# More TensorE measurement rows (half-height row tiles, transposes, half-width column tiles) in the scratch `trial` section that runs before the decoder

A Trainium2 kernel in Tile, reviewed for correctness before it was run.

## The reference

~~~python
import math
import jax, jax.numpy as jnp
from jax import lax
import numpy as np
D_MODEL = 1024
BATCH = 1
SEQ = 512
DEPTH = 2
N_MIXERS = 2
N_GLA_LAYERS = (DEPTH + 1) // 2
N_SB_LAYERS = DEPTH // 2
D_FF = 2816
EPS = 1e-6
GLA_HEADS = 4
GLA_DK = D_MODEL // 2
GLA_DV = D_MODEL
GLA_HK = GLA_DK // GLA_HEADS
GLA_HV = GLA_DV // GLA_HEADS
GLA_GATE_RANK = 16
GLA_GATE_TAU = 16.0
GLA_CHUNK = 64
GLA_IN_COLS = GLA_DK + GLA_DK + GLA_DV + GLA_DV + GLA_GATE_RANK
SB_HEADS = 16
SB_HD = D_MODEL // SB_HEADS
SB_QBLOCK = 128
SB_IN_COLS = 3 * D_MODEL
kernel_name = "hybrid_gla_stickbreaking_macaron"
def rmsnorm(x, g):
    xf = x.astype(jnp.float32)
    y = xf * lax.rsqrt(jnp.mean(xf * xf, axis=-1, keepdims=True) + EPS)
    return (y * g.astype(jnp.float32)).astype(x.dtype)
def swiglu(h, w_gate, w_up, w_down):
    return (jax.nn.silu(h @ w_gate) * (h @ w_up)) @ w_down
def gla_mixer(h, w_in, w_gk2, b_gk, o_norm, w_out):
    B, S, _ = h.shape
    nc = S // GLA_CHUNK
    proj = h @ w_in
    q, k, v, g, gk_lr = jnp.split(
        proj, [GLA_DK, 2 * GLA_DK, 2 * GLA_DK + GLA_DV, 2 * GLA_DK + 2 * GLA_DV], axis=-1)
    log_a = jax.nn.log_sigmoid((gk_lr @ w_gk2 + b_gk).astype(jnp.float32)) / GLA_GATE_TAU
    def to_chunks(t, d):
        return t.astype(jnp.float32).reshape(B, nc, GLA_CHUNK, GLA_HEADS, d).transpose(1, 0, 3, 2, 4)
    qc = to_chunks(q, GLA_HK) * (GLA_HK ** -0.5)
    kc = to_chunks(k, GLA_HK)
    vc = to_chunks(v, GLA_HV)
    bc = jnp.cumsum(to_chunks(log_a, GLA_HK), axis=3)
    causal = jnp.tril(jnp.ones((GLA_CHUNK, GLA_CHUNK), dtype=bool))
    def step(state, inp):
        q_t, k_t, v_t, b_t = inp
        o_inter = jnp.einsum('bhtk,bhkv->bhtv', q_t * jnp.exp(b_t), state)
        diff = b_t[:, :, :, None, :] - b_t[:, :, None, :, :]
        decay = jnp.exp(jnp.where(causal[:, :, None], diff, -jnp.inf))
        scores = jnp.einsum('bhtk,bhtsk,bhsk->bhts', q_t, decay, k_t)
        o_intra = jnp.einsum('bhts,bhsv->bhtv', scores, v_t)
        b_last = b_t[:, :, -1, :]
        k_dec = k_t * jnp.exp(b_last[:, :, None, :] - b_t)
        state = jnp.exp(b_last)[..., None] * state + jnp.einsum('bhsk,bhsv->bhkv', k_dec, v_t)
        return state, o_inter + o_intra
    state0 = jnp.zeros((B, GLA_HEADS, GLA_HK, GLA_HV), jnp.float32)
    _, o = lax.scan(step, state0, (qc, kc, vc, bc))
    o = o.transpose(1, 0, 3, 2, 4).reshape(B, S, GLA_HEADS, GLA_HV)
    o = rmsnorm(o, o_norm).reshape(B, S, GLA_DV)
    o = o.astype(h.dtype) * jax.nn.silu(g)
    return o @ w_out
def sb_mixer(h, w_in, w_out):
    B, S, _ = h.shape
    nb = S // SB_QBLOCK
    q, k, v = jnp.split(h @ w_in, 3, axis=-1)
    def heads(t):
        return t.reshape(B, S, SB_HEADS, SB_HD).transpose(0, 2, 1, 3)
    q, k, v = heads(q), heads(k), heads(v)
    q_blocks = q.reshape(B, SB_HEADS, nb, SB_QBLOCK, SB_HD).transpose(2, 0, 1, 3, 4)
    s_pos = jnp.arange(S)
    scale = 1.0 / math.sqrt(SB_HD)
    def block(args):
        idx, q_blk = args
        z = jnp.einsum('bhtd,bhsd->bhts', q_blk, k).astype(jnp.float32) * scale
        t_pos = idx * SB_QBLOCK + jnp.arange(SB_QBLOCK)
        mask = s_pos[None, :] < t_pos[:, None]
        sp = jnp.where(mask, jax.nn.softplus(z), 0.0)
        rem = lax.cumsum(sp, axis=3, reverse=True) - sp
        weights = jnp.where(mask, jnp.exp(jax.nn.log_sigmoid(z) - rem), 0.0)
        return jnp.einsum('bhts,bhsd->bhtd', weights.astype(v.dtype), v)
    o = lax.map(block, (jnp.arange(nb), q_blocks))
    o = o.transpose(1, 0, 3, 2, 4).reshape(B, S, D_MODEL)
    return o @ w_out
def setup_inputs(seed: int = 0) -> dict:
    key = jax.random.key(seed)
    ks = jax.random.split(key, 24)
    f32 = jnp.float32
    def nrm(k, shape, fan_in, gain=1.0):
        return jax.random.normal(k, shape, f32) * (gain * fan_in ** -0.5)
    def gain(k, shape):
        return 1.0 + 0.02 * jax.random.normal(k, shape, f32)
    return {
        "x": jax.random.normal(ks[0], (BATCH, SEQ, D_MODEL), f32),
        "ffn1_norm": gain(ks[1], (DEPTH, D_MODEL)),
        "ffn1_w_gate": nrm(ks[2], (DEPTH, D_MODEL, D_FF), D_MODEL),
        "ffn1_w_up": nrm(ks[3], (DEPTH, D_MODEL, D_FF), D_MODEL),
        "ffn1_w_down": nrm(ks[4], (DEPTH, D_FF, D_MODEL), D_FF),
        "mix_norm": gain(ks[5], (DEPTH, D_MODEL)),
        "ffn2_norm": gain(ks[6], (DEPTH, D_MODEL)),
        "ffn2_w_gate": nrm(ks[7], (DEPTH, D_MODEL, D_FF), D_MODEL),
        "ffn2_w_up": nrm(ks[8], (DEPTH, D_MODEL, D_FF), D_MODEL),
        "ffn2_w_down": nrm(ks[9], (DEPTH, D_FF, D_MODEL), D_FF),
        "gla_w_in": nrm(ks[10], (N_GLA_LAYERS, D_MODEL, GLA_IN_COLS), D_MODEL),
        "gla_w_gk2": nrm(ks[11], (N_GLA_LAYERS, GLA_GATE_RANK, GLA_DK), GLA_GATE_RANK),
        "gla_b_gk": 0.1 * jax.random.normal(ks[12], (N_GLA_LAYERS, GLA_DK), f32),
        "gla_o_norm": gain(ks[13], (N_GLA_LAYERS, GLA_HV)),
        "gla_w_out": nrm(ks[14], (N_GLA_LAYERS, GLA_DV, D_MODEL), GLA_DV),
        "sb_w_in": nrm(ks[15], (N_SB_LAYERS, D_MODEL, SB_IN_COLS), D_MODEL),
        "sb_w_out": nrm(ks[16], (N_SB_LAYERS, D_MODEL, D_MODEL), D_MODEL),
        "final_norm": gain(ks[17], (D_MODEL,)),
    }
def reference(x, ffn1_norm, ffn1_w_gate, ffn1_w_up, ffn1_w_down, mix_norm,
              ffn2_norm, ffn2_w_gate, ffn2_w_up, ffn2_w_down,
              gla_w_in, gla_w_gk2, gla_b_gk, gla_o_norm, gla_w_out,
              sb_w_in, sb_w_out, final_norm):
    for i in range(DEPTH):
        x = x + 0.5 * swiglu(rmsnorm(x, ffn1_norm[i]), ffn1_w_gate[i], ffn1_w_up[i], ffn1_w_down[i])
        h = rmsnorm(x, mix_norm[i])
        j = i // N_MIXERS
        if i % N_MIXERS == 0:
            y = gla_mixer(h, gla_w_in[j], gla_w_gk2[j], gla_b_gk[j], gla_o_norm[j], gla_w_out[j])
        else:
            y = sb_mixer(h, sb_w_in[j], sb_w_out[j])
        x = x + y.astype(x.dtype)
        x = x + 0.5 * swiglu(rmsnorm(x, ffn2_norm[i]), ffn2_w_gate[i], ffn2_w_up[i], ffn2_w_down[i])
    return rmsnorm(x, final_norm)
_drawn_inputs = setup_inputs
def setup_inputs(seed=0):
    import zlib
    import numpy as np
    out = dict(_drawn_inputs(seed))
    spreads = {}
    factors = {'ffn1_norm': 3.835, 'ffn2_norm': 5.783, 'gla_o_norm': 15.75, 'final_norm': 8.246}
    for name, (base, spread) in spreads.items():
        noise = np.random.default_rng([zlib.crc32(name.encode()), seed]).standard_normal(out[name].shape)
        drawn = base * np.exp(spread * noise) if base else spread * noise
        out[name] = __import__('jax').numpy.asarray(drawn.astype(out[name].dtype))
    for name, factor in factors.items():
        out[name] = (out[name] * factor).astype(out[name].dtype)
    return out
~~~

## The kernel before

This version passed the check below.

Parts that the change does not touch are left out, as marked.

~~~python
from contextlib import ExitStack
import numpy as np
import concourse.bass as bass
import concourse.tile as tile
from concourse import mybir
from concourse.masks import make_identity
from concourse._compat import with_exitstack
F32 = mybir.dt.float32
F32R = mybir.dt.float32r
BF16 = mybir.dt.bfloat16
U8 = mybir.dt.uint8
AF = mybir.ActivationFunctionType
ALU = mybir.AluOpType
PSUM = bass.MemoryType.PSUM
P = 128
T = 512
D = 1024
KD = D // P
FF = 2816
NT = T // P
EPS = 1e-6
LEVELS = (64, 32, 16, 8, 4, 2, 1)
NEG = -1.0e30
def turns(t):
    return t.rearrange("p (two n) -> p n two", two=2)
def flat(ps):
# ... lines 27 to 30 left out
def decoder(ctx: ExitStack, tc: tile.TileContext, a: dict, out: bass.AP):
    nc = tc.nc
    cp = ctx.enter_context(tc.tile_pool(name="cp", bufs=1))
    xp = ctx.enter_context(tc.tile_pool(name="xp", bufs=1))
    np_ = ctx.enter_context(tc.tile_pool(name="np", bufs=8))
    wp = ctx.enter_context(tc.tile_pool(name="wp", bufs=4))
    sp = ctx.enter_context(tc.tile_pool(name="sp", bufs=1))
    pp = ctx.enter_context(tc.tile_pool(name="pp", bufs=1, space=PSUM))
# ... lines 39 to 41 left out
    def psum(name, tag=None):
# ... lines 43 to 45 left out
        return pp.tile([P, T], F32, tag=tag, bufs=banks[tag], name=name)
    ident = cp.tile([P, P], F32, name="ident")
    make_identity(nc, ident)
    gT = cp.tile([P, 51], F32, name="gT")
    nc.vector.memset(gT[:, 50:51], 1.0)
    ones = gT[:, 50:51].to_broadcast([P, P])
    one_r = cp.tile([P, 16], F32R, name="one_r")[:, 0:1]
    ones_r = one_r.to_broadcast([P, P])
    xs = [xp.tile([P, T], F32, name=f"x{k}") for k in range(KD)]
# ... lines 55 to 62 left out
    class Chunk:
        def __init__(self, src, n, m):
            self.src, self.n, self.m, self.t = src, n, m, None
            self.pool = None
            self.few = False
        def load(self):
            if self.t is None:
                if self.pool is not None:
                    self.t = self.pool.tile([P, self.n, self.m], F32, tag="raw0", bufs=4, name="raw0")
                elif self.few:
                    self.t = st["few"].tile([P, self.n, self.m], F32, tag="rawd", bufs=2, name="rawd")
                else:
                    self.t = wp.tile([P, self.n, self.m], F32, tag="raw", bufs=2, name="raw")
# ... lines 76 to 79 left out
    class Entry:
# ... lines 81 to 95 left out
        def parts(self, r, n, m, after):
            few = n * m < 1024
            if few:
                h, l = (
                    st["few"].tile([P, n * m], F32R, tag="v" + t, bufs=1, name="w" + t) for t in "hl"
                )
            else:
                h, l = (wp.tile([P, n * m], F32R, tag="w" + t, bufs=4, name="w" + t) for t in "hl")
# ... lines 104 to 202 left out
    def back(w, r0, nf, hs, scale, nxt, late=0, tags=(None,) * 8):
        for dh in range(2):
            accs = []
            units = []
            for f0 in range(0, nf, 4):
                n = min(4, nf - f0)
                src = w[r0 + f0 * P : r0 + (f0 + n) * P, dh * 512 : dh * 512 + 512]
                ch = Chunk(src.rearrange("(f p) c -> p f c", p=P), n, 512)
                for u in range(0, n, 2):
                    units.append((f0 + u, (ch, (lambda t, u=u: t[:, u : u + 2]), 2, 512)))
# ... lines 213 to 224 left out
            def prod(W, u, kk, m, f, acc=acc):
                wh, wl = W[u]
                s = slice(m * P, (m + 1) * P)
                mm3(acc(m), wh[:, kk, s], wl[:, kk, s], hs[f][0], hs[f][1], f == 0, f == nf - 1)
            if nf == KD and late:
# ... lines 230 to 259 left out
    def down(w, r0, nf, hs, part, nxt, late=0, homes=()):
        nd = KD // nf
        src = w[r0 : r0 + nf * P, part * nd * P : (part + 1) * nd * P]
        ch = Chunk(src.rearrange("(f p) c -> p f c", p=P), nf, nd * P)
        ch.few = True
        def body(W):
            (wh, wl), = W
            acc = []
            def prod(m, fs):
                if m == len(acc):
                    acc.append(psum("ps_d"))
                s = slice(m * P, (m + 1) * P)
                for f in fs:
                    mm3(acc[m], wh[:, f, s], wl[:, f, s], hs[f][0], hs[f][1], f == 0, f == nf - 1)
# ... lines 274 to 276 left out
            for m in range(nd):
# ... lines 278 to 280 left out
                if m < len(homes):
                    d = sp.tile([P, T], F32, tag=homes[m], name="d")
# ... lines 283 to 294 left out
    def seven_down(pool, w, r0, hs, part):
        H = T // 2
# ... lines 297 to 302 left out
        def halves():
            lo, up = (c.load().rearrange("p (c two) d -> p two c d", two=2) for c in (lower, upper))
            return lo[:, 0], lo[:, 1], up[:, 0], up[:, 1]
        def sums_12(_):
            a11, _, a21, a22 = halves()
            s = v["s12"] = pool().tile([P, 4, 256], F32, tag="s", bufs=4, name="s12")
# ... lines 309 to 311 left out
        def sums_34(_):
            a11, a12, a21, _ = halves()
            s = v["s34"] = pool().tile([P, 4, 256], F32, tag="s", bufs=4, name="s34")
# ... lines 315 to 317 left out
        def prod(ps, w, k0, m, b, first):
            for c in range(2):
                bh, bl = (turns(t) for t in hs[c][b])
                wh, wl = (t[:, k0 + c, m * P : (m + 1) * P] for t in w)
                for n, (l_, r_) in enumerate(((wh, bh), (wl, bh), (wh, bl))):
                    st["pe"] = nc.tensor.matmul(
                        ps, l_, r_, start=first and c + n == 0, stop=c == 1 and n == 2, skip_group_check=True
                    ).ins
# ... lines 326 to 328 left out
        def low_34(k0, added):
            t, (h, l) = v["s34"], v["second"].W[0]
            if k0 == 0:
                v["cast"] = True
                for k in (slice(0, 2), slice(2, 4)):
                    with behind(v["copied"]):
                        nc.scalar.copy(h[:, k], t[:, k])
            k = slice(k0, k0 + 2)
            with behind(added):
                nc.vector.tensor_tensor(out=l[:, k], in0=t[:, k], in1=h[:, k].bitcast(F32), op=ALU.subtract)
        def body_1(W):
            a11, s, v["a2"] = W
            ws, zs, qs = [], [], []
            for m in range(2):
                ws.append(psum("ps_w")[:, 0:H])
                prod(ws[m], a11, 0, m, "b11", True)
            for m in range(2):
                zs.append(psum("ps_z")[:, 0:H])
                with ahead():
                    v["copied"] = nc.scalar.copy(zs[m], ws[m]).ins
            yield
            ps = psum("ps_q")
# ... lines 351 to 355 left out
            if v["second"].W is None:
                v["second"].view()
                v["second"].W = [tuple(wp.tile([P, 4, 256], F32R, tag="w" + t, bufs=4, name="w" + t) for t in "hl")]
                low_34(0, added)
            yield
            for m in range(2):
                prod(ws[m], s, 2, m, "t2", False)
                added = add(m, 0, 1, flat(ws[m]))
            if "cast" in v:
                low_34(2, added)
            yield
            for m in range(2):
                prod(zs[m], v["a2"], 0, m, "b21", False)
                add(m, 0, 0, flat(zs[m]))
            v["w"], v["q"] = ws, qs
            yield
        def body_2(W):
            (s,) = W
            ws, qs = v["w"], v["q"]
            u3 = pool().tile([P, 2, H], F32, tag="c", bufs=1, name="u3")
            for m in range(2):
                prod(ws[m], s, 0, m, "t3", False)
                nc.scalar.copy(pair(u3[:, m]), flat(ws[m]))
                add(m, 1, 1, pair(u3[:, m]))
            yield
# ... lines 381 to 385 left out
            for m in range(2):
                prod(ws[m], v["a2"], 2, m, "t4", False)
                add(m, 1, 0, flat(ws[m]))
            yield
        units = [(lower, lambda t: halves()[0], 2, 256), (lower, sums_12, 4, 256), (lower, lambda t: halves()[1::2], 4, 256)]
# ... lines 391 to 395 left out
    def back_tok(w, r0, nf, hs, done):
        units = []
        for dh in range(2):
            src = w[r0 : r0 + nf * P, dh * 512 : dh * 512 + 512]
            ch = Chunk(src.rearrange("(f p) c -> p f c", p=P), nf, 512)
            for u in range(0, nf, 2):
                units.append((ch, (lambda t, u=u: t[:, u : u + 2]), 2, 512))
        def body(W):
            for i in range(NT):
                s = slice(i * P, (i + 1) * P)
                for dh in range(2):
                    cuts = (0, 256, 512) if (i, dh) == (NT - 1, 1) else (0, 512)
                    for c0, c1 in zip(cuts, cuts[1:]):
                        ps = psum("ps_bt")[:, 0 : c1 - c0]
                        c = slice(c0, c1)
                        for f in range(nf):
                            wh, wl = W[dh * (nf // 2) + f // 2]
                            hh, hl = hs[f]
                            mh, ml = turns(wh[:, f % 2, c]), turns(wl[:, f % 2, c])
                            mm(ps, hh[:, s], mh, f == 0, False)
                            mm(ps, hh[:, s], ml, False, False)
# ... lines 417 to 421 left out
    def sumsq(k):
        if k == 0:
            st["ss"] = sp.tile([P, T], F32, tag="ss", name="ss")
            nc.scalar.activation(st["ss"], xs[k], AF.Square)
        else:
            sq = sp.tile([P, T], F32, tag="sq", name="sq")
            nc.scalar.activation(sq, xs[k], AF.Square)
            nc.vector.tensor_tensor(out=st["ss"], in0=st["ss"], in1=sq, op=ALU.add)
    def prep(k, gi):
# ... lines 431 to 433 left out
        h = np_.tile([P, T], F32R, tag="xh", name="xh")
        l = np_.tile([P, T], F32R, tag="xl", name="xl")
# ... lines 436 to 450 left out
    def rstd_1(sums, more):
        y = sp.tile([P, 1], F32, tag="ry", bufs=2, name="ry")
        nc.scalar.activation(y, sums, AF.Sqrt, bias=more)
        v = sp.tile([P, 1], F32, tag="rq", bufs=2, name="rv")
        nc.vector.tensor_tensor(out=v, in0=sums, in1=more, op=ALU.add)
        r = sp.tile([P, 1], F32, tag="r4", bufs=2, name="r1")
# ... lines 457 to 460 left out
    def rstd(sums, n):
        v = sp.tile([P, n], F32, tag="rv", bufs=2, name="rv")
        nc.vector.tensor_scalar(out=v, in0=sums, scalar1=1.0 / D, scalar2=EPS, op0=ALU.mult, op1=ALU.add)
        y = sp.tile([P, n], F32, tag="ry", bufs=2, name="ry")
        st["sqrt"] = nc.scalar.activation(y, v, AF.Sqrt).ins
        nc.vector.reciprocal(y, y)
        q = sp.tile([P, n], F32, tag="rq", bufs=2, name="rq")
# ... lines 468 to 470 left out
        r4 = sp.tile([P, n], F32, tag="r4", bufs=2, name="r4")
        nc.vector.tensor_tensor(out=r4, in0=y, in1=q, op=ALU.mult)
        return r4
    def stats_b(tag=None):
        ps = psum("ps_R", tag)
        dgs = sp.tile([P, T], F32, tag="ss", name="dg")
        for i in range(NT):
            dg = dgs[:, i * P : (i + 1) * P]
            nc.vector.tensor_scalar(
                out=dg, in0=ident, scalar1=st["r4"][:, i : i + 1], scalar2=None, op0=ALU.mult
            )
            nc.tensor.matmul(
                ps[:, i * P : (i + 1) * P], ones, dg, start=i == 0, stop=i == NT - 1, skip_group_check=True
            )
        st["R"] = sp.tile([P, T], F32, tag="sq", name="R")
        nc.vector.tensor_copy(st["R"], ps)
    def sums_wide(pool, after):
        ss = st["ss"]
        h = sp.tile([P, T], F32R, tag="sq", name="sh")
        nc.scalar.copy(h, ss)
        l = pool.tile([P, T], F32R, tag="t", name="sl")
        nc.vector.tensor_tensor(out=l, in0=ss, in1=h.bitcast(F32), op=ALU.subtract)
        st["wide"] = ps = psum("ps_R")
        for r, ins, first in ((h, after[0], True), (l, after[1], False)):
            with tc.high_priority(100), tc.issue_after(ins):
                mm(ps, ones_r, turns(r), first, not first)
    def rstd_wide():
        ps = st["wide"]
        v = sp.tile([P, T], F32, tag="ss", name="v")
# ... lines 500 to 502 left out
        y = st["R"] = sp.tile([P, T], F32, tag="sq", name="R")
# ... lines 504 to 529 left out
    class FFN:
        GROUPS = ((0, 2), (2, 4), (4, 6), (6, 8), (8, 9), (9, 11))
        NORMED, SEVEN, AHEAD = 6, 2, 2
        DOWN_SEVEN = (1, 3)
        SEVEN_UP = (2, 3, 4, 5, 6, 7, 8, 9, 10)
        HOMES = {0: ("d",), 2: ("d",), 4: ("d", "ss", "sq")}
# ... lines 536 to 612 left out
        def seven(self, ch, group=None):
            H = T // 2
            s12, v = [None], {}
            def sums_12(t):
                s = s12[0] = self.tp.tile([P, KD, P], F32, tag="s", bufs=4, name="s12")
# ... lines 618 to 620 left out
            def sums_34(t):
                s = self.tp.tile([P, KD, P], F32, tag="s", bufs=4, name="s34")
# ... lines 623 to 625 left out
            def prod(o, w, w0, b, first=True, c0=0):
                for j in range(4):
                    bh, bl = (turns(t) for t in b(j))
                    wh, wl = (t[:, w0 + j, c0 : c0 + P] for t in w)
                    for n, (l_, r_) in enumerate(((wh, bh), (wl, bh), (wh, bl))):
                        st["pe"] = nc.tensor.matmul(
                            o, l_, r_, start=first and j + n == 0, stop=j == 3 and n == 2, skip_group_check=True
                        ).ins
# ... lines 634 to 643 left out
            def body_1(W):
# ... lines 645 to 649 left out
                o0, o1 = v["o"] = [self.tp.tile([P, T], F32, tag="t", name=n) for n in ("o0", "o1")]
# ... lines 651 to 667 left out
            def body_2(W):
# ... lines 669 to 672 left out
                u3 = self.tp.tile([P, H], F32, tag="c", bufs=1, name="u3")
# ... lines 674 to 711 left out
        def t_half(self, i, j):
            h, l = self.ts[2 * j + i // 2]
            c = slice(i % 2 * 256, i % 2 * 256 + 256)
            return h[:, c], l[:, c]
        def scaled(self, k):
            t = self.tp.tile([P, T], F32, tag="t", name="xn")
# ... lines 718 to 726 left out
        def normed_input(self):
            self.n, self.ts = [None] * KD, [None] * KD
            H = T // 2
            def sub(o, p, q):
                nc.vector.tensor_tensor(out=o, in0=p, in1=q, op=ALU.subtract)
            def piece(j):
                x, y = self.scaled(j), self.scaled(j + 4)
                for k, t in ((j, x), (j + 4, y)):
                    h = self.hp.tile([P, T], F32R, tag="nh", bufs=8, name="nh")
                    l = self.hp.tile([P, T], F32R, tag="nl", bufs=8, name="nl")
                    self.n[k] = self.cut(h, l, t)
                ts = self.tp.tile([P, 4, H], F32, tag="s", bufs=4, name="ts")
# ... lines 739 to 744 left out
        def sums(self):
            def piece(i):
                h = np_.tile([P, T], F32R, tag="xh", name="th")
                l = np_.tile([P, T], F32R, tag="xl", name="tl")
                self.ts[i] = self.cut(h, l, self.ts[i].rearrange("p a b -> p (a b)"))
            return [lambda i=i: piece(i) for i in (0, 1, 2, 4, 6, 3, 5, 7)]
        def evac_g(self, ps):
            t = self.tp.tile([P, T], F32, tag="t", name="t")
# ... lines 753 to 756 left out
        def evac_u(self, ps, group):
            t = self.tp.tile([P, T], F32, tag="t", name="t")
# ... lines 759 to 769 left out
        def close(self, t, group):
            h = self.hp.tile([P, T], F32R, tag="hh", name="hh")
            l = self.hp.tile([P, T], F32R, tag="hl", name="hl")
# ... lines 773 to 777 left out
        def close_second(self, o0, o1, group):
            b, H = self.hs[group][-1], T // 2
            ts = self.tp.tile([P, 4, H], F32, tag="s", bufs=4, name="ts")
# ... lines 781 to 786 left out
            def two():
                return (self.hp.tile([P, T], F32R, tag=t, name=t) for t in ("hh", "hl"))
            h, l = self.cut(*two(), o1)
            b["b21"], b["b22"] = (h[:, 0:H], l[:, 0:H]), (h[:, H:T], l[:, H:T])
            h, l = self.cut(*two(), ts[:, 0:2].rearrange("p a b -> p (a b)"))
            b["t1"], b["t2"] = (h[:, 0:H], l[:, 0:H]), (h[:, H:T], l[:, H:T])
            if len(self.hs[group]) == 1:
# ... lines 794 to 796 left out
            else:
                h = sp.tile([P, T], F32R, tag="sq", name="t34")
                l = sp.tile([P, T], F32R, tag="ss", name="t34")
                self.cut(h, l, ts[:, 2:4].rearrange("p a b -> p (a b)"))
                b["t3"], b["t4"] = (h[:, 0:H], l[:, 0:H]), (h[:, H:T], l[:, H:T])
        def run(self, between=None):
            with tc.tile_pool(name="hp", bufs=8, reuse_waits="tile") as self.hp, tc.tile_pool(
# ... lines 804 to 835 left out
    class GLA:
# ... lines 837 to 854 left out
        def page(self, name):
            return self.qp.tile([P, T], F32, tag="q", name=name)
# ... lines 857 to 873 left out
        def evac_g(self, j, ps):
            self.gn[j] = self.gp.tile([P, T], F32, tag="g", name="gn")
            nc.vector.tensor_tensor(out=pair(self.gn[j]), in0=flat(ps), in1=pair(st["R"]), op=ALU.mult)
            s = self.ep.tile([P, T], F32, tag="s", bufs=2, name="sg")
# ... lines 878 to 886 left out
        def gate_weights(self):
            gr = self.ep.tile([P, KD, 16], F32, tag="gr", bufs=1, name="gr")
            with nc.allow_non_contiguous_dma("gate columns"):
                nc.gpsimd.dma_start(gr, cols(self.w_in, 3072, 16))
            self.gs = gs = self.ep.tile([P, KD, P], F32R, tag="gs", bufs=1, name="gs")
# ... lines 892 to 896 left out
            w2 = self.gp.tile([P, T], F32, tag="g", name="w2")
# ... lines 898 to 902 left out
            self.w2 = self.gp.tile([P, T], F32R, tag="g", name="w2r")
            nc.scalar.copy(self.w2, w2)
            low = slice(96, P)
            nc.vector.tensor_tensor(out=self.w2[low], in0=w2[low], in1=self.w2[low].bitcast(F32), op=ALU.subtract)
            one = self.ep.tile([P, 64], F32R, tag="one", bufs=1, name="one")[:, 0:1]
            nc.scalar.copy(one, gT[:, 50:51])
            self.ones = one.to_broadcast([P, P])
            self.tri = self.ep.tile([P, P], F32, tag="tri", bufs=1, name="tri")
            nc.gpsimd.dma_start(self.tri, a["c_tri"])
            lf = self.ep.tile([P, len(LEVELS) * P // 2], F32, tag="e", name="lf")
            nc.gpsimd.dma_start(lf, a["c_lvl"])
            self.lvl = self.ep.tile([P, len(LEVELS) * P // 2], U8, tag="lvl", bufs=1, name="lvl")
            nc.vector.tensor_copy(self.lvl, lf)
            self.ga = self.gp.tile([P, T], F32R, tag="g", name="ga")
            nc.gpsimd.memset(self.ga.bitcast(F32), 1.0)
        def gate_low(self):
            self.psg = psum("ps_gk", "z")
            for k in range(KD):
                mm(self.psg, self.gs[:, k], turns(st["h"][k]), k == 0, False)
                mm(self.psg, self.gs[:, k], turns(st["l"][k]), False, k == KD - 1)
        def gate_logits(self):
            ga, t = self.ga, self.ep.tile([P, T], F32, tag="e", name="gl")
# ... lines 925 to 931 left out
            for i in range(NT):
                ps = psum("ps_z", "z")
                mm(ps, ga[:, i * P : (i + 1) * P], turns(self.w2), True, True)
                t = self.gp.tile([P, T], F32, tag="g", name="la")
                nc.scalar.activation(pair(t), flat(ps), AF.Abs)
# ... lines 937 to 948 left out
        def levels(self, h):
            q, k, b = self.q[h], self.k[h], self.b[h]
            H = P // 2
            self.S[h] = S = self.hp.tile([P, NT, P], F32, tag="S", bufs=3, name="S")
            def prepare(B):
                def halves(t):
                    r = t.rearrange("p (n two c) -> p n two c", two=2, c=B)
                    return r[:, :, 0, :], r[:, :, 1, :]
                e = self.ep.tile([P, T], F32, tag="e", name="e")
# ... lines 958 to 965 left out
            def seconds(t, B):
                return t.rearrange("p (n m two c) -> p n m two c", n=NT, two=2, c=B)[:, :, :, 1, :]
            def level(ps, e, B):
                r = ps.rearrange("p (n m c) -> p n m c", n=NT, c=B)
# ... lines 970 to 972 left out
            def pick(ps, li):
                B = LEVELS[li]
# ... lines 975 to 988 left out
            for i in range(NT):
                for c in (0, H):
                    s = slice(i * P + c, i * P + c + H)
                    mm(halves[0][c : c + H, i * H : i * H + H], k[:, s], q[:, s], True, True)
            for ps, e, B in zip(halves[1:], es, LEVELS):
                level(ps, e, B)
            es = [prepare(LEVELS[3])]
            for c in (0, H):
                one = ident[c : c + H, c : c + H].unsqueeze(1).to_broadcast([H, NT, H])
                nc.vector.tensor_tensor(
                    out=S[c : c + H, :, c : c + H],
# ... lines 1000 to 1016 left out
        def output(self, h):
# ... lines 1018 to 1021 left out
            kd = ep.tile([P, T], F32, tag="e", name="kd")
# ... lines 1023 to 1030 left out
            eb = hp.tile([P, T], F32, tag="eb", name="eb")
            act(eb, b, AF.Exp)
            el = hp.tile([P, NT], F32, tag="el", name="el")
# ... lines 1034 to 1038 left out
            for i in range(3):
                s = slice(i * P, (i + 1) * P)
                nc.tensor.transpose(ps[:, s], kd[:, s], ident)
            kt = hp.tile([P, n3], F32, tag="kt", name="kt")
            nc.scalar.copy(kt, ps[:, 0:n3])
# ... lines 1044 to 1048 left out
            for i, o in enumerate(os):
                nc.tensor.matmul(
                    o,
                    kt[:, i * P : (i + 1) * P],
# ... lines 1053 to 1057 left out
            for i, o in enumerate(os):
                s = hp.tile([P, 256], F32, tag="st", bufs=6, name="st")
# ... lines 1060 to 1069 left out
            for vb in range(2):
                ps = psum("ps_o", "t")
                c0 = h * 256 + vb * P
                for i in range(NT):
                    s = slice(i * P, (i + 1) * P)
                    mm(ps[:, s], v[i][:, c0 : c0 + P], S[:, i], True, i == 0)
                    if i > 0:
                        mm(ps[:, s], sts[i - 1][:, vb * P : (vb + 1) * P], eb[:, s], False, True)
                po.append(ps)
            sq, t = (ep.tile([P, T], F32, tag="e", name="osq") for _ in range(2))
# ... lines 1080 to 1083 left out
            sh = ep.tile([P, T], F32R, tag="e", name="sh")
            sl = ep.tile([P, T], F32R, tag="e", name="sl")
# ... lines 1086 to 1088 left out
            ps = psum("ps_on", "o")
            mm(ps, self.ones, turns(sh), True, False)
            mm(ps, self.ones, turns(sl), False, True)
            vv = ep.tile([P, T], F32, tag="e", name="vv")
            nc.vector.tensor_scalar(
                out=pair(vv), in0=flat(ps), scalar1=1.0 / 256, scalar2=EPS, op0=ALU.mult, op1=ALU.add
            )
            y = ep.tile([P, T], F32, tag="y", bufs=2, name="y")
            act(y, vv, AF.Ln)
            act(y, y, AF.Exp, scale=-0.5)
            y2 = ep.tile([P, T], F32, tag="y", bufs=2, name="y2")
# ... lines 1100 to 1111 left out
        def close(self, h):
            for j in (2 * h, 2 * h + 1):
                nc.vector.tensor_tensor(out=self.on[j], in0=self.on[j], in1=self.gn[j], op=ALU.mult)
                hh = self.gp.tile([P, T], F32R, tag="g", name="oh")
                hl = self.qp.tile([P, T], F32R, tag="q", name="ol")
# ... lines 1117 to 1126 left out
        def run(self):
            with ExitStack() as es:
                self.qp = es.enter_context(tc.tile_pool(name="qp", bufs=12, reuse_waits="tile"))
                self.gp = es.enter_context(tc.tile_pool(name="gp", bufs=8, reuse_waits="tile"))
                vp = es.enter_context(tc.tile_pool(name="vp", bufs=1, reuse_waits="tile"))
                self.hp = es.enter_context(tc.tile_pool(name="hp2", bufs=2, reuse_waits="tile"))
                self.ep = es.enter_context(tc.tile_pool(name="ep", bufs=6, reuse_waits="tile"))
                self.v = [vp.tile([P, D], F32, name=f"v{i}") for i in range(NT)]
# ... lines 1135 to 1177 left out
    class SB:
        BK = {3: (0, 0), 2: (1, 0), 1: (2, 0), 0: (2, 256)}
        WID = (512, 384, 384)
        TW = (512, 512, 256)
        AHEAD = 5
# ... lines 1183 to 1198 left out
        def evac_q(self, p, ps):
            t = self.qp.tile([P, T], F32, tag="n", bufs=2, name="n")
# ... lines 1201 to 1203 left out
            def parts(cast):
                for e in range(2):
                    own, oth = slice(e * 64, e * 64 + 64), slice(64 - e * 64, 128 - e * 64)
                    m = self.qp.tile([P, T], F32R, tag="mq", name="mq")
                    cast(m[own], t[own])
# ... lines 1209 to 1213 left out
        def evac_k(self, p, ps):
            t = self.qp.tile([P, T], F32, tag="n", bufs=2, name="n")
            nc.vector.tensor_tensor(out=pair(t), in0=flat(ps), in1=pair(st["R"]), op=ALU.mult)
            def parts(cast):
                for e in range(2):
                    own, oth = slice(e * 64, e * 64 + 64), slice(64 - e * 64, 128 - e * 64)
                    m = self.qp.tile([P, T], F32R, tag="kh", name="kh")
                    l = self.qp.tile([P, T], F32R, tag="kl", name="kl")
# ... lines 1222 to 1235 left out
        def logits(self, o_, l_, r_, first, last=False):
            nc.tensor.matmul(o_, l_, r_, start=first, stop=last, skip_group_check=True)
        def mask(self, bk, ps, first):
            w = self.WID[bk]
# ... lines 1240 to 1253 left out
        def weights_log(self, p, e):
# ... lines 1255 to 1257 left out
            for bk, tiles in ((1, (2,)), (2, (1, 0)), (0, (3,))):
# ... lines 1259 to 1261 left out
                for n_, i in enumerate(tiles):
                    c0, n = self.BK[i][1], max(2, i + 1) * P
                    ts_ = slice(i * P, (i + 1) * P)
                    self.logits(ps[:, c0 : c0 + n], m[:, ts_], kh[:, 0:n], n_ == 0 and not ahead)
                    self.logits(ps[:, c0 : c0 + n], m[:, ts_], kl[:, 0:n], False, ahead and i == tiles[-1])
                if not ahead:
                    self.mask(bk, ps, False)
                r = self.hp.tile([P, w], F32, tag=f"r{bk}", name="r")
                l = self.hp.tile([P, w], F32, tag=f"l{bk}", bufs=1, name="l")
# ... lines 1271 to 1274 left out
                for i in tiles:
                    c = slice(self.BK[i][1], self.BK[i][1] + (i + 1) * P)
                    nc.vector.tensor_tensor_scan(
                        out=l[:, c][:, ::-1],
# ... lines 1279 to 1287 left out
        def weights(self, p, e):
            ys = self.ys.pop((p, e))
            self.wt[p, e] = wt = []
            for bk, blocks in ((0, (0,)), (1, (1, 3)), (2, (2,))):
# ... lines 1292 to 1294 left out
                for j in blocks:
                    for i in range(j, NT):
                        yb, yc = self.BK[i]
                        nc.tensor.transpose(ps[:, c0 : c0 + P], ys[yb][:, yc + j * P : yc + (j + 1) * P], ident)
                        c0 += P
                t = self.hp.tile([P, w], F32, tag=f"w{bk}", name="wt")
# ... lines 1301 to 1303 left out
        def values(self, p):
            po = psum("ps_oT", "o")
            for j in range(NT):
                bk, c0 = ((0, 0), (1, 0), (2, 0), (1, 384))[j]
                n = T - j * P
                for e in range(2):
                    c = (2 * p + e) * 64
                    nc.tensor.matmul(
                        po[e * 64 : e * 64 + 64, j * P : T],
                        self.v[j][:, c : c + 64],
# ... lines 1314 to 1317 left out
            h = self.op.tile([P, T], F32R, tag="oh", name="oh")
            l = self.op.tile([P, T], F32R, tag="ol", name="ol")
# ... lines 1320 to 1322 left out
        def run(self):
            with ExitStack() as es:
                vp = es.enter_context(tc.tile_pool(name="vp2", bufs=1, reuse_waits="tile"))
                self.op = es.enter_context(tc.tile_pool(name="op", bufs=8, reuse_waits="tile"))
                self.qp = es.enter_context(tc.tile_pool(name="qp2", bufs=4, reuse_waits="tile"))
                self.hp = es.enter_context(tc.tile_pool(name="hp3", bufs=2, reuse_waits="tile"))
                self.v = [vp.tile([P, D], F32, name=f"w{i}") for i in range(NT)]
                self.ys, self.wt, self.zs = {}, {}, {}
                self.later, self.hold = [], False
                self.idb = vp.tile([P, P], BF16, name="idb")
                self.negm = vp.tile([P, P], BF16, name="negm")
                nc.vector.tensor_copy(self.idb, ident)
                nc.gpsimd.dma_start(self.negm, a["c_neg"])
                new_norm()
# ... lines 1337 to 1375 left out
    def to_tokens(tp):
        st["tp"] = tp
        fin = st["fin"] = tp.tile([P, D], F32, tag="s", bufs=4, name="fin")
        nc.gpsimd.dma_start(fin, a["final_norm"].partition_broadcast(P))
        for hf in range(2):
            ps = [psum("ps_T") for _ in range(NT)]
            for m in range(4):
                for i in range(NT):
                    nc.tensor.transpose(
                        ps[i][:, m * P : (m + 1) * P], xs[hf * 4 + m][:, i * P : (i + 1) * P], ident
                    )
            for i in range(NT):
# ... lines 1388 to 1391 left out
    def last(dh, i, ps, c0, c1):
        x, fin = xt[i, dh], st["fin"]
        c = slice(c0, c1)
        xc = pair(x[:, c])
        nc.vector.scalar_tensor_tensor(out=xc, in0=flat(ps), scalar=0.5, in1=xc, op0=ALU.mult, op1=ALU.add)
# ... lines 1397 to 1399 left out
        if end:
            junk = sp.tile([P, T], F32, tag="ss", name="junk")
# ... lines 1402 to 1406 left out
        if dh == 0:
            st["xf"] = st["tp"].tile([P, T], F32, tag="s", bufs=4, name="xf")
            nc.vector.tensor_tensor(out=st["xf"], in0=x, in1=fin[:, 0:T], op=ALU.mult)
            st["sum"] = sp.tile([P, 1], F32, tag="rv", bufs=2, name="sum")
# ... lines 1411 to 1433 left out
    def begin(ip):
        pin = tc.keep_in_program_order
        gls = [ip.tile([r, P], F32, name=f"gl{n}") for n, r in enumerate((16, 34))]
# ... lines 1437 to 1445 left out
        x0 = ip.tile([P, 4, NT, 256], F32, name="x0")
        entries = {"g": feed.q[0], "u": feed.q[1], "q": feed.q[2]}
        raw = {}
        for nm, c in zip("guqr", phases[0].lead):
            c.pool = ip
            raw[nm] = c.t = ip.tile([P, KD, P], F32, tag="raw0", bufs=4, name="raw0")
        def load_x(qr):
            rows = a["x"][0].rearrange("(i p) d -> p i d", p=P)
            nc.sync.dma_start(x0[:, qr], rows[:, :, qr * 256 : qr * 256 + 256])
        def load_w(nm, hf):
            k = slice(hf * 4, hf * 4 + 4)
            nc.sync.dma_start(raw[nm][:, k], entries[nm].units[0][0].src[:, k])
        load_x(0), load_w("g", 0), load_w("u", 0), load_x(1)
        load_x(2), load_w("g", 1), load_x(3), load_w("u", 1)
        for c in phases[0].lead[2:]:
            nc.sync.dma_start(c.t, c.src)
        gains(1, ("mix_norm", "ffn2_norm", "gla_o_norm"))
        W = {}
        for nm, e in entries.items():
            W[nm] = tuple(
                wp.tile([P, KD * P], F32R, tag="w" + t, bufs=4, name="w" + t).rearrange("p (n m) -> p n m", m=P)
# ... lines 1467 to 1469 left out
        nh, nl = (
            [np_.tile([P, T], F32R, tag="x" + t, name="x" + t) for _ in range(KD)] for t in "hl"
        )
        st["nh"], st["nl"], st["ss"] = nh, nl, None
        sums = [ip.tile([P, NT], F32, name=f"sums{n}") for n in range(4)]
        n4 = lambda tag: sp.tile([P, NT], F32, tag=tag, bufs=2, name=tag)
        v, y, q, r4 = n4("rv"), n4("ry"), n4("rq"), n4("r4")
        dgs = sp.tile([P, T], F32, tag="ss", name="dg")
        st["r4"], st["R"] = r4, sp.tile([P, T], F32, tag="sq", name="R")
        psg = psum("ps_g")
        pst = {k: psum("ps_x") for k in range(5)}
        acc = {nm: psum("ps_f") for nm in "gu"}
        quarter = lambda nm: slice(0, KD) if nm[0] == "q" else slice(4 * int(nm[1]), 4 * int(nm[1]) + 4)
        def ones_(n):
            for _ in range(n):
                pin(nc.tensor.matmul(acc["u"][:, 0:P], ones, ones, start=True, stop=True))
        def turn(k):
            if k not in pst:
                pst[k] = psum("ps_x")
            for i in range(NT):
                x = x0[:, k // 2, i, (k % 2) * P : (k % 2 + 1) * P]
                pin(nc.tensor.transpose(pst[k][:, i * P : (i + 1) * P], x, ident))
        count = {"g": 0, "u": 0}
        def product(o):
            nm, kind, k = o[0], o[1], int(o[2])
            count[nm] += 1
            st["pe"] = pin(
                nc.tensor.matmul(
                    acc[nm],
                    W[nm][kind == "w"][:, k],
                    turns((nl if kind == "l" else nh)[k]),
                    start=count[nm] == 1,
                    stop=count[nm] == 3 * KD,
                )
            ).ins
        def spread():
            pst["R"] = psum("ps_R")
            for i in range(NT):
                c = slice(i * P, (i + 1) * P)
                pin(
                    nc.tensor.matmul(
                        pst["R"][:, c], ones, dgs[:, c], start=i == 0, stop=i == NT - 1, skip_group_check=True
                    )
                )
        def square(o, scalar):
# ... lines 1515 to 1517 left out
            junk = ip.tile([P, T], F32, tag="j" if scalar else "jv", bufs=2, name="junk")
# ... lines 1519 to 1548 left out
        def mean():
            for m in range(2):
                pin(
                    nc.vector.tensor_tensor(
                        out=v.rearrange("p (m two) -> p two m", two=2)[:, m],
                        in0=sums[m][:, 0:2],
                        in1=sums[2 + m][:, 0:2],
# ... lines 1556 to 1561 left out
        def newton():
# ... lines 1563 to 1567 left out
            for i in range(NT):
                pin(
                    nc.vector.tensor_scalar(
                        out=dgs[:, i * P : (i + 1) * P], in0=ident, scalar1=r4[:, i : i + 1], scalar2=None, op0=ALU.mult
                    )
                )
# ... lines 1574 to 1597 left out
        def emit(e, o):
            n = o[1:]
            if o == "gains":
                pin(nc.tensor.transpose(psg[:, 0:16], gls[0], ident[0:16, 0:16]))
            elif o == "R":
                spread()
# ... lines 1604 to 1627 left out
            ready = [e for e, o in todo.items() if o and done.issuperset(needs(e, o[0]))]
            assert ready, {e: o[:1] for e, o in todo.items()}
            for e in ready:
                done.add(todo[e][0])
                emit(e, todo[e].pop(0))
        phases[0].defer += [(feed.q[i].evac, acc[nm]) for i, nm in enumerate("gu")]
        feed.pos = 2
        ps = psum("ps_g")
        pin(nc.tensor.transpose(ps[:, 0:34], gls[1], ident[0:34, 0:34]))
        nc.scalar.copy(gT[:, 16:50], ps[:, 0:34])
    def trial(ip):
        src = ip.tile([P, T], F32, name="src")
        nc.vector.memset(src, 1.0)
        mv = [ip.tile([P, T], F32R, name=f"mv{i}") for i in range(2)]
        ws = [ip.tile([P, KD, P], F32R, name=f"ws{i}") for i in range(2)]
        for t in mv:
            nc.scalar.copy(t, src)
        for t in ws:
            for k in (0, 4):
                nc.scalar.copy(t[:, k : k + 4].rearrange("p n m -> p (n m)"), src)
        ps = psum("ps_pr", "a")
        long = [ip.tile([P, 32 * P], F32R, name=f"long{i}") for i in range(2)]
        for t in long:
            for k in range(8):
                nc.scalar.copy(t[:, k * T : k * T + T], src)
        def row(n, step=1, m=P, same=False, two=2, of=ws):
            for i in range(20):
                w = of[i % 3 == 1]
                if of is ws:
                    w = w[:, 0 if same else i // 3, 0:m]
                else:
                    k = (i // 3) % step
                    w = w[:, k : k + (m - 1) * step + 1 : step]
                r = mv[i % 3 == 2][:, 0:n]
                if two > 1:
                    r = r.rearrange("p (a n) -> p n a", a=two)
                nc.tensor.matmul(ps[0:m, 0:n], w, r, start=True, stop=True)
        for n in (128, 192, 224, 240, 256, 272, 288, 320, 384, 512):
            row(n)
        row(256, m=96)
        row(256, m=64)
        row(256, same=True)
        row(224, m=64)
        row(256, two=4)
        row(256, two=8)
        for step in (1, 2, 4, 8, 16, 32):
            row(256, step=step, of=long)
        for step in (2, 8, 16, 32):
            row(224, step=step, of=long)
        big = [ip.tile([P, 1024], F32, name=f"b{i}") for i in range(3)]
        for t in big:
            for k in (0, T):
                nc.vector.tensor_copy(t[:, k : k + T], src)
        hs = ip.tile([P, 1024], F32R, name="hs")
        ls = ip.tile([P, 1024], F32R, name="ls")
        def perm(t):
            return t.rearrange("p (k two n) -> p k n two", two=2, n=64)
        def nat(t):
            return t.rearrange("p (k n two) -> p k n two", two=2, n=64)
        for i in range(4):
            nc.scalar.copy(hs, big[i % 3])
            nc.vector.tensor_tensor(out=ls, in0=big[i % 3], in1=hs.bitcast(F32), op=ALU.subtract)
        for i in range(4):
            nc.scalar.copy(perm(hs), nat(big[i % 3]))
            nc.vector.tensor_tensor(out=perm(ls), in0=nat(big[i % 3]), in1=perm(hs).bitcast(F32), op=ALU.subtract)
        for i in range(4):
            nc.vector.tensor_scalar(out=big[0], in0=big[1], scalar1=2.0, scalar2=1.0, op0=ALU.mult, op1=ALU.add)
    with tc.tile_pool(name="pr", bufs=1) as ip:
        trial(ip)
    with tc.tile_pool(name="ip", bufs=1) as ip:
        begin(ip)
    for ph in phases[:-1]:
        ph.run()
    st["sq"] = gT[:, 0 : 2 * NT + 1]
    phases[-1].run(between=to_tokens)
_INS = [
# ... lines 1704 to 1716 left out
def kernel(**inputs):
# ... lines 1718 to 1723 left out
    for name, v in host.items():
        arrays[f"in_{name}_dram"] = v
        args[name] = nc.dram_tensor(
            f"in_{name}_dram", v.shape, mybir.dt.from_np(v.dtype), kind="ExternalInput"
        ).ap()
    out = nc.dram_tensor("out_0_dram", (1, T, D), F32, kind="ExternalOutput").ap()
# ... lines 1730 to 1734 left out
~~~

## The change

The `trial` section issues rows of matmuls on constant data so that their issue rate can be read from a trace, and the real decoder then runs unchanged. The change adds 64-row matmuls alternating between the lower and upper partitions, and the same matmuls grouped by half. It also adds full and half-height transposes, and a mixed sequence of full, row-tiled and column-tiled products. Two more PSUM tiles and one small fp32 SBUF tile carry the new work, and none of it feeds the output.

~~~diff
--- before.py
+++ after.py
@@ -1645,8 +1645,10 @@
         for t in ws:
             for k in (0, 4):
                 nc.scalar.copy(t[:, k : k + 4].rearrange("p n m -> p (n m)"), src)
         ps = psum("ps_pr", "a")
+        big0 = ip.tile([P, 256], F32, name="big0")
+        nc.vector.memset(big0, 1.0)
         long = [ip.tile([P, 32 * P], F32R, name=f"long{i}") for i in range(2)]
         for t in long:
             for k in range(8):
                 nc.scalar.copy(t[:, k * T : k * T + T], src)
@@ -1673,8 +1675,38 @@
         for step in (1, 2, 4, 8, 16, 32):
             row(256, step=step, of=long)
         for step in (2, 8, 16, 32):
             row(224, step=step, of=long)
+        two = [psum("ps_p2", "z"), psum("ps_p3", "z")]
+        idr = slice(0, 64), slice(64, P)
+        for n in (512, 256, 128):
+            for i in range(20):
+                r = idr[i % 2]
+                nc.tensor.matmul(
+                    two[i % 2][:, 0:n], ws[0][r, i // 3], turns(mv[i % 3 == 2][:, 0:n])[r], start=True, stop=True
+                )
+        for n in (256,):
+            for i in range(20):
+                r = idr[i // 10]
+                nc.tensor.matmul(
+                    two[i % 2][:, 0:n], ws[0][r, i // 3], turns(mv[i % 3 == 2][:, 0:n])[r], start=True, stop=True
+                )
+        for i in range(20):
+            nc.tensor.transpose(ps[:, i % 4 * P : i % 4 * P + P], src[:, i % 4 * P : i % 4 * P + P], ident)
+        for i in range(20):
+            r = idr[i % 2]
+            nc.tensor.transpose(two[i % 2][:, i // 2 % 4 * 64 : i // 2 % 4 * 64 + 64], src[r, i // 2 % 4 * P : i // 2 % 4 * P + P], ident[r, r])
+        for g in range(3):
+            for i in range(4):
+                nc.tensor.matmul(ps[:, 0:256], ws[0][:, i], turns(mv[0][:, 0:256]), start=True, stop=True)
+            for i in range(4):
+                r = idr[i % 2]
+                nc.tensor.matmul(two[i % 2][:, 0:256], ws[0][r, i], turns(mv[0][:, 0:256])[r], start=True, stop=True)
+            for i in range(4):
+                nc.tensor.matmul(ps[:, 0:256], ws[0][:, i], turns(mv[0][:, 0:256]), start=True, stop=True)
+            for i in range(4):
+                c = idr[i % 2]
+                nc.tensor.matmul(ps[c, 0:256], src[:, i * P : i * P + 64], big0[:, 0:256], start=True, stop=True)
         big = [ip.tile([P, 1024], F32, name=f"b{i}") for i in range(3)]
         for t in big:
             for k in (0, T):
                 nc.vector.tensor_copy(t[:, k : k + T], src)
~~~

## The check

The check is the build for the chip, then a run in the instruction-level simulator with its race detector on. The run must end, and the outputs must be finite and agree with the reference within bounds. The ways it can end:

A. it passes
B. a data race: two accesses to the same memory (SBUF, PSUM or DRAM) that nothing orders, a PSUM bank conflict among them
C. a semaphore race: a wait that different increments can meet, or an increment or clear that is not ordered with a wait and can change what the wait sees
D. deadlock or hang: instructions wait on each other for ever, whether the build finds the cycle, the simulator stops, or the run times out
E. NaN or inf turns up in an output or on the way
F. wrong values: finite, but they differ from the reference by more than the check allows
G. a read of memory that was never written or still holds another tile's data, or an access out of bounds
H. the build refuses the kernel: no space, an operand or instruction that the hardware rules do not allow, or a check of the builder such as low-precision accumulation
I. the chip stops the program with an error

## The review, before the run

**Data flow.** The new instructions read only `ws[0]`, `mv`, `src`, `ident` and `big0`. The new matmuls and transposes write only `ps` and `two`, and nothing reads those results. A wrong product here cannot reach `out`, so F and E need some side effect on the decoder.

**Uninitialised reads.**
- `src` is set over all 512 columns, and `mv` is a full copy of it.
- Each `ws` tile is covered by two 512-element copies, `k in (0, 4)`.
- `big0` gets `nc.vector.memset(big0, 1.0)` over its 256 columns, and all 256 are read.
- `ident` is complete since `make_identity`.

**Indices.**
- `i // 3` is at most 6 of 8.
- Full transposes use `i % 4 * P + P`, at most 512.
- Half transposes write at most 4·64 = 256 columns and read `src` up to 512.
- `ident[r, r]` is 64×64 and starts on the same partitions as `src[r, ...]`.
- `src[:, i * P : i * P + 64]` ends at 448.
- The parameter `two=2` of `row` is separate from the new list `two`.

**Shapes.**
- Row tiles have K=64, M=128 and N at most 512 fp32, which is one bank. Operands start at partition 0 or 64.
- Transposes take [64,128] to [128,64] in fp32. `begin` already transposes a 16-partition input with `ident[0:16, 0:16]`.
- Column tiles write `ps[c, 0:256]` at partition 0 or 64 with plain fp32 operands. The existing `values` writes `po[e * 64 : e * 64 + 64, ...]` the same way.
- A combination with no visible precedent is float32r at K=64 starting at partition 64. The Trainium skill's TensorE page allows row positions 0/32/64/96 and states no float32r exception. A builder rule against it would give H.

**PSUM slots.** `two = [psum("ps_p2", "z"), psum("ps_p3", "z")]` keeps two tiles of tag `z` alive through interleaved writes. With `banks["z"] == 1`, the first write of `two[1]` would wait for `two[0]`, which is written again later. The table is among the omitted lines. `gate_logits` loops over `psum("ps_z", "z")` in a way that wants at least two banks, but does not prove it. `ps` has tag `a`, so it does not compete. If untagged calls choose their tag from a counter that tagged calls also advance, the eight tiles opened in `begin` could shift. Explicit tags are already used irregularly, which makes that unlikely.

**Ordering inside PSUM.** TensorE is the only engine touching `ps` and `two` here. The skill's TensorE page says matmuls start and end in program order. In the first loop and the half transposes, the lower half always writes `two[0]` and the upper half `two[1]`, so concurrent row tiles use different banks.

The loop with `r = idr[i // 10]` mixes them. At i = 8, 9, 10, 11 the row halves are low, low, high, high and the banks are 0, 1, 0, 1. Writes of the same bank by different halves are two instructions apart. The skill's PSUM page warns that different row tiles must not write one bank at the same time. i=9 queues behind i=8 on the same rows, so i=10 starts after i=8 has streamed. A strict detector could still object. Column tiles of one bank are allowed together.

**Handover to `begin`.** The next writers of these banks are TensorE instructions in the same stream, and slot release covers them. The `pr` pool closes before `ip` opens, as before.

**SBUF space.** The trial pool holds about 2 + 4 + 8 + 32 + 12 + 8 = 66 KiB per partition, plus 1 KiB for `big0`. The outer pools visible come to roughly 104 KiB. The sum fits under about 208 KiB.

**Semaphores and numerics.** All waits are generated, and the decoder's arithmetic is untouched.

Least trusted place: the two live `z` tiles, then float32r on the upper 64 rows.

A 74%, B 5%, C 1%, D 8%, E 1%, F 2%, G 1%, H 7%, I 1%

Forecast: A

## The result

The version failed with a data race.

~~~text
PsumBankConflict: PSUM bank conflict (core 0): PE WRITE(ps_p3_646) and the earlier PE WRITE(ps_p3_646) both use PSUM bank 4, partitions 0-31, and nothing orders them: the earlier instruction is PE instruction #580 and engine PE is only synchronized with PE instructions through #0. PSUM collision: two Tensor Engine matmuls from different row tiles (stationary operands at SBUF partitions 64 and 0, tiling mode 64x128) write the same PSUM bank quadrant (partitions 0-127 and 0-127) without ordering. The PE array runs different row tiles of one tiling mode concurrently; on trn2 this is NRT error 1004 (PSUM_COLLISION) at 4 or more fp32 columns per matmul and silently wrong sums at 1-2 columns. Order the two with a semaphore wait, or put them on different banks. (neuron-cc's scheduler fences such pairs, in a pass concourse does not run; Tile serializes the accesses to each PSUM bank.)
Prior Instruction I-706 :  PE Matmult out=[dt.float32@ps_p3_646_set:[[512, 128], [1, 128]]] in=[dt.float32r@mv0_94_set+32768:[[512, 64], [1, 64], [64, 2]], dt.float32r@ws0_96_set+66304:[[1024, 64], [1, 128]]] start_tensor_calc=True stop_tensor_calc=True tile_size=(64, 128) tile_position=(64, 0) 
Current Instruction I-708 :  PE Matmult out=[dt.float32@ps_p3_646_set:[[512, 128], [1, 256]]] in=[dt.float32r@mv0_94_set:[[512, 64], [1, 128], [128, 2]], dt.float32r@ws0_96_set:[[1024, 64], [1, 128]]] start_tensor_calc=True stop_tensor_calc=True tile_size=(64, 128) tile_position=(0, 0) 
~~~

## The repair

A later version passed the same check. Against the failing version:

~~~diff
--- before.py
+++ after.py
@@ -1680,21 +1680,21 @@
         idr = slice(0, 64), slice(64, P)
         for n in (512, 256, 128):
             for i in range(20):
                 r = idr[i % 2]
                 nc.tensor.matmul(
                     two[i % 2][:, 0:n], ws[0][r, i // 3], turns(mv[i % 3 == 2][:, 0:n])[r], start=True, stop=True
                 )
         for n in (256,):
             for i in range(20):
-                r = idr[i // 10]
+                r = idr[0]
                 nc.tensor.matmul(
-                    two[i % 2][:, 0:n], ws[0][r, i // 3], turns(mv[i % 3 == 2][:, 0:n])[r], start=True, stop=True
+                    two[0][:, 0:n], ws[0][r, i // 3], turns(mv[i % 3 == 2][:, 0:n])[r], start=True, stop=True
                 )
         for i in range(20):
             nc.tensor.transpose(ps[:, i % 4 * P : i % 4 * P + P], src[:, i % 4 * P : i % 4 * P + P], ident)
         for i in range(20):
             r = idr[i % 2]
             nc.tensor.transpose(two[i % 2][:, i // 2 % 4 * 64 : i // 2 % 4 * 64 + 64], src[r, i // 2 % 4 * P : i // 2 % 4 * P + P], ident[r, r])
         for g in range(3):
             for i in range(4):
                 nc.tensor.matmul(ps[:, 0:256], ws[0][:, i], turns(mv[0][:, 0:256]), start=True, stop=True)
~~~

## Why

The fault lies in the second added loop, which breaks a pairing that the first one keeps.

The first loop picks `r = idr[i % 2]` and writes `two[i % 2][:, 0:n]`. Partitions 0 to 63 therefore always write `two[0]`, and partitions 64 to 127 always write `two[1]`. Each half is a row tile, reported as `tile_size=(64, 128)`. Its stationary operand has 128 columns, so either half writes all 128 output partitions. Separate banks are what keep the two halves apart.

The second loop picks `r = idr[i // 10]` but still writes `two[i % 2][:, 0:n]`. Its first ten trips run on the lower half and write both banks.

The operands identify the two instructions:
- **Prior, I-706.** It writes 128 columns of `ps_p3` from `tile_position=(64, 0)`, so it is an upper-half trip with n = 128. The offset 66304 of `ws0` is 64·1024 + 768, and 768 is 6·128, so `i // 3` is 6. With i odd, this is trip i = 19 of the first loop, the last trip of its last round.
- **Current, I-708.** It writes 256 columns of `ps_p3` from `tile_position=(0, 0)`, with `ws0` at offset 0. So `i // 3` is 0, and a write to `two[1]` needs i odd, which makes it trip i = 1 of the second loop.

Between them in the code stands only trip i = 0 of the second loop, lower half into `two[0]`. Bank 4 is thus written from rows 64 to 127 and then from rows 0 to 63. No wait orders the two: `engine PE is only synchronized with PE instructions through #0`. The checker does not accept program order on TensorE as ordering between different row tiles of one tiling mode that write the same PSUM bank quadrant.

The same loop holds further pairs of this kind that the run never reached. Trip 10 writes `two[0]` from the upper half after trip 8 wrote it from the lower half. Trip 11 is upper after trip 9 lower on `two[1]`. That the checker would report them is not run.

The repair sets `r = idr[0]` and `two[0][:, 0:n]`, so the whole loop is lower half into `two[0]`. The latest writer of `two[0]` in the first loop, trip 18, is also lower half. The last earlier write of `two[1]` is upper half, and the half transposes that follow keep lower with `two[0]` and upper with `two[1]`. In the added lines no bank changes row half any more.

Both edited lines are needed by the same count (neither alone was run). With only `r = idr[0]`, trip 1 still writes `two[1]` from the lower half. With only `two[0]`, trip 10 writes it from the upper half right after trip 9 from the lower.

This removes the conflicting pairs and does not merely quiet the checker. It costs the measurement, because the loop no longer goes from one half to the other. Writing `two[i // 10]` while keeping `r = idr[i // 10]` would hold the pairing and the two groups (not run).

The other added lines are unchanged in the passing version: both z tiles, the float32r row tiles, the transposes, the column tiles and `big0`. None of them had to change, although the first loop's last trip, a float32r row tile on a z tile, is the earlier half of the reported pair.

Two things stay open. The message says `Tile serializes the accesses to each PSUM bank`, yet no wait stood here, and nothing shown explains why. Whether a full-array instruction between two row halves would count as ordering is not settled either.

## On a chip

Potentially yes: different row tiles of one tiling mode writing one bank quadrant at the same time raise error 1004 at 4 or more columns, and these write 128 and 256, although the results are never read. This rests on the tool message and on the skill page that the review cites for the row-tile rule. Whether these very instructions overlap in time, with one matmul between them, is not shown.

## The review in hindsight

The review found the faulty loop, cited the right rule, and noted of trips 8 to 11: "Writes of the same bank by different halves are two instructions apart." It then excused the pair: "i=9 queues behind i=8 on the same rows, so i=10 starts after i=8 has streamed. A strict detector could still object." That takes a guess about timing for an order. The end of streaming is not the end of the PSUM write, since a matmul drains while the next one fills. No wait in the code stands between the two, and the check includes a race detector.

It also looked for conflicting pairs only inside that loop, at trips 8 to 11. The reported pair crosses the loop boundary: trip 19 of the n = 128 round is upper half into `two[1]`, and trip 1 of the next loop is lower half into `two[1]`. Writing the pair (half, bank) for each trip of both loops would have shown it.

B got 5%, below the slot deadlock and the float32r refusal. The first rested on a table that the printed code omits, the second on a missing precedent, and neither happened.

## What to carry to other kernels

When matmuls use part of the array's rows, list for each one the row tile and the PSUM bank, and compare each write with the earlier writes of that bank, not only the previous one, across loop boundaries too. Two row tiles of one mode may run at the same time, so program order on TensorE does not by itself keep their writes apart, and the checker refused a pair that had another matmul between them. Give each row tile its own bank, or put a wait on the earlier matmul's completion semaphore between them. In a loop, derive the bank and the row half from the same index expression.
